# A change to a kernel

A Trainium2 kernel in raw Bass. Each change is traced through the code before it is run; then its result is given, and at the end why.

## The inputs

From the reference program:

~~~python
D_MODEL = 1024
BATCH = 1
SEQ = 512
DEPTH = 1
CHUNK = 64
Q_BLOCK = 2 * CHUNK
MIX_WIDTH = D_MODEL
POOL_WIDTH = MIX_WIDTH // 2
POOL_WINDOWS = (2, 4, 8, 16)
POOL_GROUP = POOL_WIDTH // len(POOL_WINDOWS)
ATTN_WIDTH = MIX_WIDTH - POOL_WIDTH
ATTN_HEADS = 8
HEAD_DIM = ATTN_WIDTH // ATTN_HEADS
IN_WIDTH = POOL_WIDTH + 3 * ATTN_WIDTH + ATTN_HEADS
PEER_HEADS = 8
PEER_KEYS = 128
PEER_EXPERTS = PEER_KEYS * PEER_KEYS
PEER_QUERY = 256
PEER_TOPK = 16
PEER_TOKEN_BLOCK = 128
EPS = 1e-6
kernel_name = "hybrid_pool_fox_peer_block"
_drawn_inputs = setup_inputs
def setup_inputs(seed: int = 0) -> dict:
    key = jax.random.key(seed)
    ks = jax.random.split(key, 16)
    f32 = jnp.float32
    nrm = lambda k, shape, s: jax.random.normal(k, shape, f32) * s
    return {
        "x": jax.random.normal(ks[0], (BATCH, SEQ, D_MODEL), f32),
        "norm1_g": 1.0 + nrm(ks[1], (DEPTH, D_MODEL), 0.02),
        "w_in": nrm(ks[2], (DEPTH, D_MODEL, IN_WIDTH), D_MODEL ** -0.5),
        "b_forget": jax.random.uniform(ks[3], (DEPTH, ATTN_HEADS), f32, 1.0, 4.0),
        "q_norm_g": 1.0 + nrm(ks[4], (DEPTH, ATTN_HEADS, HEAD_DIM), 0.02),
        "k_norm_g": 1.0 + nrm(ks[5], (DEPTH, ATTN_HEADS, HEAD_DIM), 0.02),
        "w_pool": nrm(ks[6], (DEPTH, len(POOL_WINDOWS), POOL_GROUP, POOL_GROUP), POOL_GROUP ** -0.5),
        "pool_scale": 1.0 + nrm(ks[7], (DEPTH, POOL_WIDTH), 0.02),
        "w_out": nrm(ks[8], (DEPTH, MIX_WIDTH, D_MODEL), MIX_WIDTH ** -0.5),
        "norm2_g": 1.0 + nrm(ks[9], (DEPTH, D_MODEL), 0.02),
        "w_query": nrm(ks[10], (DEPTH, D_MODEL, PEER_HEADS * PEER_QUERY), D_MODEL ** -0.5),
        "peer_sub_keys": nrm(ks[11], (DEPTH, 2, PEER_KEYS, PEER_QUERY // 2), (PEER_QUERY // 2) ** -0.5),
        "expert_u": nrm(ks[12], (DEPTH, PEER_EXPERTS, D_MODEL), D_MODEL ** -0.5),
        "expert_v": nrm(ks[13], (DEPTH, PEER_EXPERTS, D_MODEL), PEER_HEADS ** -0.5),
    }
def setup_inputs(seed=0):
    import zlib
    import numpy as np
    out = dict(_drawn_inputs(seed))
    spreads = {}
    factors = {'q_norm_g': 17.762, 'k_norm_g': 17.301, 'pool_scale': 8.341, 'norm2_g': 12.949}
    for name, (base, spread) in spreads.items():
        noise = np.random.default_rng([zlib.crc32(name.encode()), seed]).standard_normal(out[name].shape)
        drawn = base * np.exp(spread * noise) if base else spread * noise
        out[name] = __import__('jax').numpy.asarray(drawn.astype(out[name].dtype))
    for name, factor in factors.items():
        out[name] = (out[name] * factor).astype(out[name].dtype)
    return out
~~~

## The kernel

This version passes the check below. Parts that the changes do not touch are left out, as marked.

~~~python
import concourse.bass as bass
from concourse import mybir
from contextlib import ExitStack
F32 = mybir.dt.float32
F32R = mybir.dt.float32r
U32 = mybir.dt.uint32
BF16 = mybir.dt.bfloat16
ALU = mybir.AluOpType
ACT = mybir.ActivationFunctionType
AX = mybir.AxisListType
P = 128
T = 512
D = 1024
KD = D // P
TB = T // P
HEADS, DH = 8, 64
WINDOWS = (2, 4, 8, 16)
PH = 8
TOPK = 16
NKEY = 128
NCH = 128
PAD = 16
EPS = 1e-6
LOWEST = -3.0e38
VALUES = (0, 1, 2, 3)
F_W = 4
QK_W = tuple(range(5, 13))
POOL_W, OUT_W, EARLY_W = 13, 17, 25
UP_EARLY = 4
NQ = 2 * PH
QUERY_W = EARLY_W + UP_EARLY
UP_W = QUERY_W + NQ
V_W = UP_W + NCH - UP_EARLY
END_W = V_W + NCH
RAW, SPLIT = 3, 4
FIRST = P
DT = T - FIRST
DB = DT // P
ROWS = 8
PICKS = PH * TOPK
GROUP = 4
GROUPS = DT // GROUP
HALF = 64
HALVES = DT // HALF
KEPT = 2
SENT = HALVES - KEPT
HALF_GROUPS = HALF // GROUP
QUAD = 4
QUADS = NCH // QUAD
LOADS = 3
VRAW = 7
UPS_RETR, UPS_SOFT, UPS_GATE = 64, 8, 48
UP_SOFT = UP_EARLY + UPS_RETR
UP_GATE = UP_SOFT + UPS_SOFT
UP_REST = UP_GATE + UPS_GATE
CHUNK_GROUPS = GROUPS // UPS_GATE
DOTS_ROUND = 8
DOTS_RETR = 32
DOTS_WAIT, DOTS_SOFT = 5, 13
DOTS_GATE = DOTS_RETR + DOTS_SOFT
PIECES = 8
C_ID, C_MASK, C_IOTA, C_BLOCK, C_ONES, C_CNT, C_EPS = 0, 128, 256, 384, 512, 640, 704
N_CONST = 705
G1, G2, QG, KG, PS, BF = 0, 8, 16, 20, 24, 28
N_VEC = 29
def program(nc, xT, wst, vecs, consts, w_pool, keysT, uT, u, v, out):
    g_dram = nc.dram_tensor("gates_dram", (SENT, P, NCH, HALF), F32, kind="Internal").ap()
    a_dram = nc.dram_tensor("a_dram", (NCH // 2, P, 2, DT), F32, kind="Internal").ap()
    f_dram = nc.dram_tensor("forget_dram", (HEADS, T), F32, kind="Internal").ap()
    v_rows = v.rearrange("c p n -> (c p) n")
    ctx = ExitStack()
    with ctx:
        def sb(name, shape, dt=F32, where=ctx, side=None):
            return where.enter_context(nc.sbuf_tensor(name, shape, dt, side=side))
        def sem(name):
            return ctx.enter_context(nc.semaphore(name))
        cst = sb("cst", [P, N_CONST])
        vec = sb("vec", [P, N_VEC])
# ... lines 79 to 94 left out
        mixers = ExitStack()
        mh = sb("mh", [P, KD, T], F32R, mixers)
        ml = sb("ml", [P, KD, T], F32R, mixers)
        rinv1 = sb("rinv1", [P, T], where=mixers)
        ev = sb("ev", [P, T], where=mixers)
        root = sb("root", [P, T], where=mixers)
        qn = sb("qn", [P, 4, T], where=mixers)
        kn = sb("kn", [P, 4, T], where=mixers)
        vs = sb("vs", [P, TB, T], where=mixers)
        pr = sb("pr", [P, 2, TB, T], where=mixers)
        pT = sb("pT", [P, 2, 1280], where=mixers)
        nf = sb("nf", [P, 2, T], where=mixers)
        zc = sb("zc", [P, 2, T], where=mixers)
        sq = sb("sq", [P, 4, T], where=mixers)
        pad = sb("pad", [P, 3, PAD + T], where=mixers)
        pm = sb("pm", [P, T], where=mixers)
        newt = sb("newt", [P, T], where=mixers)
        fg = sb("fg", [HEADS, 3, T], where=mixers)
        rcol = sb("rcol", [P, TB], where=mixers)
        rmax = sb("rmax", [P, 2, TB], where=mixers)
        nmax = sb("nmax", [P, 2, TB], where=mixers)
        rsum = sb("rsum", [P, 2, TB], where=mixers)
        rrec = sb("rrec", [P, 2, TB], where=mixers)
        wp = sb("wp", [P, 4, P], where=mixers)
# ... lines 119 to 155 left out
        low = [ctx.enter_context(nc.psum_tensor(f"bank{i}", [P, T], F32)) for i in range(6)]
        wide = ctx.enter_context(nc.psum_tensor("wide", [P, 2 * T], F32))
        bank = low + [wide[:, 0:T], wide[:, T:2 * T]]
        H_BANKS = (0, 3)
        GP = 2
        SS, PV = 2, 3
        S_BANK, PT_BANK = 4, 6
        GATE_BANK, IOTA_BANK = 4, 5
# ... lines 164 to 177 left out
        g_ready, g_hi, g_lo = sem("g_ready"), sem("g_hi"), sem("g_lo")
        col_prod, col_ready = sem("col_prod"), sem("col_ready")
        early_scaled, early_done = sem("early_scaled"), sem("early_done")
        zc_ready, zc_used, v_saved = sem("zc_ready"), sem("zc_used"), sem("v_saved")
        f_taken, f_abs, f_ln, f_done, f_stored = (sem("f_taken"), sem("f_abs"), sem("f_ln"), sem("f_done"),
                                                  sem("f_stored"))
        nf_in = [sem("nf_in0"), sem("nf_in1")]
        s_ready, s_masked, e_ready, p_scaled = sem("s_ready"), sem("s_masked"), sem("e_ready"), sem("p_scaled")
# ... lines 186 to 207 left out
        FREE_BANKS = 2
        def score(h, at=(0, 0, 3, 5)):
            scores = [(k, "score", (h, b)) for b, k in enumerate(at)]
            scales = [(at[min(b + 2, 3)], "scale", (h, b)) for b in range(TB)]
            return scores[:3] + scales[:1] + scores[3:] + scales[1:]
        def head(h, n, *more):
            inner = list(more) + score(h + 1) + [(2, "transpose", (h, 2))]
            return [("transpose", (h, 0), []), ("transpose", (h, 1), []),
                    ("proj", n, sorted(inner, key=lambda item: item[0]))]
        def sums(i):
            return [(2 if i < 2 else 0, "ss", i), (3 if i < 2 else 1, "norm", i)]
        stages = [("norm1", 0, [])] + [("proj", n, []) for n in VALUES] + [("columns", 0, [])]
        stages += [("proj", F_W, []), ("proj", QK_W[0], []), ("proj", QK_W[1], sums(0))]
        stages += [("proj", QK_W[2], sums(1)), ("proj", QK_W[3], score(0, (4, 4, 5, 7)))]
        stages += head(0, QK_W[4], *sums(2)) + [("proj", QK_W[5], sums(3)), ("pv", 0, [])]
        stages += head(1, QK_W[6], *sums(4)) + [("pv", 1, [])]
        stages += head(2, QK_W[7], *sums(5)) + [("pv", 2, [])]
        stages += head(3, POOL_W, *sums(6)) + [("pv", 3, [])]
# ... lines 226 to 233 left out
        def kind(n):
            return ("f" if n == F_W else "v" if n in VALUES else "qk" if n in QK_W else "pool" if n < OUT_W
                    else "out")
        def z_of(n):
            return QK_W.index(n) if n in QK_W else n - POOL_W + len(QK_W)
        def bank_of(n):
            return n % 2
        def taken(n):
            return {"f": (f_taken, 1), "out": (x1_ready, n - OUT_W + 1)}.get(kind(n)) or (zc_ready, z_of(n) + 1)
        BEGUN, LEFT = (4, 5, 6), (0, 1, 2, 3, 7)
        SQ_QK, SQ_OUT = KD, 2 * KD
        BESIDE = (QK_W[4], QK_W[6], QK_W[7], POOL_W, POOL_W + 1, POOL_W + 2, POOL_W + 3)
        PT_AT = ((0, 512), (512, 384), (896, 384))
        KEY_AT = (0, 512, 896, 1152)
        def a_of(j):
            return act_a[:, (j // 2) % 2, j % 2, :]
        def done_up(j):
            return j - UP_EARLY + NQ + 1
        def by_dve(n):
            return n >= V_W and (n - V_W) % QUAD == QUAD - 1
        def lows(n):
            q, c = divmod(n - V_W, QUAD)
            return n + 1 if n < V_W else q + 1 if by_dve(n) else V_W + (QUAD - 1) * q + c + 1
        def raw_of(n):
            s = (n - V_W) % VRAW
            return raw[:, n % RAW, :] if n < V_W else raw[:, (V_W + s) % RAW, :] if s < RAW else xraw[:, s - RAW, :]
        def landed(n):
            c = n - V_W
            return (raw_in[n % RAW], 16 * (n // RAW + 1)) if n < V_W else (v_in[c % VRAW], 16 * (c // VRAW + 1))
        def picks_after(n):
            retr = [j for j in range(DOTS_RETR) if n == UP_W + 16 + j * 4 // 3]
            soft = [DOTS_RETR + i for i in range(DOTS_SOFT) if n == UP_W + UP_SOFT - 5 - UP_EARLY + i]
            gates = [DOTS_GATE + i for i in range(PICKS - DOTS_GATE)
                     if n == UP_W + UP_GATE - 1 - UP_EARLY + 7 * i // 12]
            downs = [PICKS + i for i in range(PICKS) if n == (V_W + i - 2 if i >= ROWS else V_W - 2 + i // 2)]
            return retr + soft + gates + downs
        block = ctx.enter_context(nc.Block())
        @block.sync
        def _(sp):
            def load_x(i):
                sp.dma_start(x[:, 2 * i:2 * i + 2, :], xT[:, 2 * i:2 * i + 2, :]).then_inc(in_x[i], 16)
            def load_quad(q):
                s, chunks = q % LOADS, slice(QUAD * q, QUAD * q + QUAD)
                if q == 0:
                    sp.wait_ge(oh_used, GROUPS)
                    sp.wait_ge(pick_ready, 1)
                    for half in range(2):
                        sp.wait_ge(gp_stored[half], 16 * PIECES * (SENT // 2))
                elif q < LOADS:
                    sp.wait_ge(w_used, V_W)
                else:
                    sp.wait_ge(W_lo, q - LOADS + 1)
                sp.dma_start(gt[s][:, :, :], g_dram[:, :, chunks, :].rearrange("h p c t -> p h (c t)"))\
                  .then_inc(gt_in[s], 16)
                for j in range(2):
                    sp.wait_ge(a_out[j], 16 * (q + 1))
                sp.dma_start(wf[s][:, :, :].rearrange("p (g c) t -> p g (c t)", g=2),
                             a_dram[2 * q:2 * q + 2].rearrange("g p c t -> p g (c t)")).then_inc(at_in[s], 16)
            def weights(n):
                if n < EARLY_W:
                    return wst[n]
                if n < QUERY_W:
                    return uT[n - EARLY_W]
                if n < UP_W:
                    return wst[EARLY_W + n - QUERY_W]
                return uT[UP_EARLY + n - UP_W] if n < V_W else v[n - V_W]
            load_x(0)
            sp.dma_start(cst[:, :], consts).then_inc(in_consts, 16)
            sp.dma_start(vec[:, :], vecs).then_inc(in_consts, 16)
            for n in range(END_W):
                if n == 4:
                    sp.dma_start(wp[:, :, :], w_pool).then_inc(in_pool, 16)
                    sp.dma_start(keys[:, :, :], keysT).then_inc(in_keys, 16)
                c = n - V_W
                for q in range(QUADS):
                    if c == (2, 3, 5)[q] if q < LOADS else c == QUAD * q - 6:
                        load_quad(q)
                if RAW <= c < VRAW:
                    sp.wait_ge(x_free, 1)
                elif c >= VRAW and by_dve(n - VRAW):
                    sp.wait_ge(v_lo, lows(n - VRAW))
                elif c >= VRAW:
                    sp.wait_ge(w_lo, lows(n - VRAW))
                elif n >= RAW:
                    sp.wait_ge(w_lo, lows(n - RAW))
                sp.dma_start(raw_of(n), weights(n)).then_inc(landed(n)[0], 16)
                if n == 0:
                    for i in range(1, 4):
                        load_x(i)
            sp.wait_ge(dve_copied, 1)
            sp.dma_start(out[0], y[:, 0:D]).then_inc(stored, 16)
            for b in range(DB):
                sp.wait_ge(act_copied, b + 1)
                sp.wait_ge(dve_copied, b + 2)
                sp.dma_start(out[1 + b], y[:, (1 + b) * D:(2 + b) * D]).then_inc(stored, 16)
            sp.wait_ge(stored, 16 * TB)
        @block.gpsimd
        def _(pool):
            for n in range(END_W):
                if not by_dve(n):
                    pool.wait_ge(w_hi, n + 1)
                    pool.tensor_tensor(wl[:, n % SPLIT, :], raw_of(n), wh[:, n % SPLIT, :].bitcast(F32),
                                       ALU.subtract).then_inc(w_lo, 1)
                for j in picks_after(n):
                    if j == 0:
                        pool.wait_ge(picks_ready, 1)
                    if j >= PICKS + ROWS:
                        pool.wait_ge(first_added, j - PICKS - ROWS + 1)
                    elif j >= ROWS:
                        pool.wait_ge(dots_done, j - ROWS + 1)
                    k = j % PICKS
                    pool.indirect_dma_start(out=picked[:, j % ROWS, :], out_offset=None, in_=u if j < PICKS else v_rows,
                                            in_offset=bass.IndirectOffsetOnAxis(ap=picks[:, k:k + 1], axis=0))\
                        .then_inc(row_in[j % ROWS], 16)
        @block.scalar
        def _(act):
            split = 0
            def hi_to(last):
                nonlocal split
                while split <= min(last, END_W - 1):
                    n, split = split, split + 1
                    act.wait_ge(*landed(n))
                    if n >= SPLIT:
                        act.wait_ge(w_used, n - SPLIT + 1)
                    act.activation(wh[:, n % SPLIT, :], raw_of(n), ACT.Copy).then_inc(w_hi, 1)
            def square(i, src):
                if i >= 4:
                    act.wait_ge(sq_used, i - 3)
                act.activation(sq[:, i % 4, :], src, ACT.Square).then_inc(sq_ready, 1)
            def forget(h):
                act.dma_start(nf[:, h % 2, :], f_dram[h:h + 1, :].broadcast_to([P, T])).then_inc(nf_in[h % 2], 16)
            act.preload_act_table_set("natural_log_exp_and_others")
            roots = 0
            for what, i in in_turn:
                if what == "norm1":
                    for k in range(KD):
                        act.wait_ge(in_x[k // 2], 16)
                        square(k, x[:, k, :])
                        act.wait_ge(g_ready, k + 1)
                        act.activation(mh[:, k, :], zc[:, k % 2, :], ACT.Copy).then_inc(g_hi, 1)
                        if k in (1, 4, 7):
                            hi_to(k // 3)
                elif what == "proj":
                    n = i
                    if n >= 2 and kind(n) != "qk":
                        hi_to(n + 3)
                    if kind(n) == "f":
                        act.wait_ge(f_abs, 1)
                        act.activation(fg[:, 1, :], fg[:, 1, :], ACT.Exp).then_inc(f_ln, 1)
                        act.wait_ge(f_ln, 1)
                        act.wait_ge(in_consts, 32)
                        act.preload_act_table_set("natural_log")
                        act.activation(fg[:, 1, :], fg[:, 1, :], ACT.Ln, bias=cst[0:HEADS, C_EPS:C_EPS + 1])\
                           .then_inc(f_ln, 1)
                        act.preload_act_table_set("natural_log_exp_and_others")
                    elif kind(n) in ("qk", "pool"):
                        z = z_of(n)
                        act.wait_ge(w_used, n + 1)
                        if z >= 2:
                            act.wait_ge(zc_used, z - 1)
                        elif z == 0:
                            act.wait_ge(g_lo, KD)
                        if kind(n) == "qk":
                            square(SQ_QK + z, bank[bank_of(n)][:, :])
                        act.activation(zc[:, z % 2, :], bank[bank_of(n)][:, :], ACT.Copy).then_inc(zc_ready, 1)
                        if kind(n) == "qk":
                            hi_to(n + 3)
                        if n == QK_W[0]:
                            act.wait_ge(f_done, 1)
                            act.dma_start(f_dram, fg[:, 2, :]).then_inc(f_stored, 16)
                        elif n == QK_W[1]:
                            act.wait_ge(f_stored, 16)
                            for h in range(2):
                                forget(h)
                    elif kind(n) == "out":
                        m = n - OUT_W
                        act.wait_ge(x1_ready, m + 1)
                        square(SQ_OUT + m, x[:, m, :])
                        act.wait_ge(g_ready, KD + m + 1)
                        act.activation(mh[:, m, :], zc[:, m % 2, :], ACT.Copy).then_inc(g_hi, 1)
                elif what == "poolmix":
                    act.wait_ge(pool_prod, i + 1)
                    act.wait_ge(in_consts, 32)
                    act.activation(hh[:, i, :], bank[SS][:, :], ACT.Copy, scale=vec[:, PS + i:PS + i + 1])\
                       .then_inc(pool_hi, 1)
                elif what == "score":
                    h, b = i
                    act.wait_ge(s_masked, TB * h + b + 1)
                    act.activation(pr[:, h % 2, b, 0:(b + 1) * P], pr[:, h % 2, b, 0:(b + 1) * P], ACT.Exp,
                                   bias=nmax[:, h % 2, b:b + 1], accum_out=rsum[:, h % 2, b:b + 1])\
                       .then_inc(e_ready, 1)
                    if b == TB - 1 and h + 2 < HEADS:
                        forget(h + 2)
                elif what == "transpose":
# ... lines 428 to 432 left out
                    act.activation(pT[:, h % 2, at:at + size], bank[PT_BANK + (3 * h + g) % 2][:, 0:size],
                                   ACT.Copy).then_inc(pt_saved, 1)
                    if g == 1 and h < HEADS - 1:
                        hi_to(BESIDE[h] + 3)
                elif what == "pv":
                    rows = slice(DH * (i % 2), DH * (i % 2) + DH)
                    act.wait_ge(pv_ready, i + 1)
                    act.activation(hh[rows, 4 + i // 2, :], bank[PV][rows, :], ACT.Copy).then_inc(att_hi, 1)
                if what == "norm1":
                    hi_to(SPLIT - 1)
                if what in ("norm1", "ss", "norm2"):
                    act.wait_ge(var_ready, roots + 1)
                    act.activation(root[:, :], bank[SS][:, :], ACT.Ln).then_inc(ln_ready, 1)
                    act.wait_ge(ln_ready, roots + 1)
                    act.activation(root[:, :], root[:, :], ACT.Exp, scale=-0.5).then_inc(root_ready, 1)
# ... lines 448 to 471 left out
            def save_scores(k):
                act.wait_ge(sc_prod, k + 1)
                act.activation(sc[:, k, :, :].rearrange("p b k -> p (b k)"), bank[S_BANK + k % 2][:, :], ACT.Copy)\
                   .then_inc(sc_saved, 1)
# ... lines 476 to 485 left out
            def up(j):
                n = UP_W + j - UP_EARLY
                if j % 2 == 0:
                    act.wait_ge(a_out[(j // 2) % 2], 16 * (j // 4))
                act.wait_ge(w_used, n + 1)
                act.activation(a_of(j), bank[n % 2][:, 0:DT], ACT.Gelu).then_inc(out_done, 1)
                hi_to(n + SPLIT)
                if j % 2:
                    act.wait_ge(out_done, done_up(j))
                    act.dma_start(a_dram[j // 2], act_a[:, (j // 2) % 2, :, :]).then_inc(a_out[(j // 2) % 2], 16)
# ... lines 496 to 526 left out
            def weights_hi(q):
                if q >= 2:
                    act.wait_ge(w_used, V_W + QUAD * (q - 1))
                act.wait_ge(wf_ready, 2 * (q + 1))
                act.activation(Wh[q % 2][:, :, :], wf[q % LOADS][:, :, :], ACT.Copy).then_inc(W_hi, 1)
# ... lines 532 to 543 left out
        def _(pe):
            def three(dst, ah, al, bh, bl, start, stop):
                pe.matmul(dst, ah, bh, start=start, stop=False)
                pe.matmul(dst, ah, bl, start=False, stop=False)
                return pe.matmul(dst, al, bh, start=False, stop=stop)
            def project(dst, s, right_h, right_l, between=None, order=range(KD), at=slice(0, T), first=0, last=KD - 1):
                for k in order:
                    if between is not None:
                        between(k)
                    done = three(dst, wh[:, s, k * P:(k + 1) * P], wl[:, s, k * P:(k + 1) * P],
                                 right_h[:, k, at], right_l[:, k, at], k == first, k == last)
                if order[-1] == last:
                    done.then_inc(w_used, 1)
            def sum_square(i, weights, start, stop):
                pe.wait_ge(sq_ready, i + 1)
                pe.matmul(bank[SS][:, :], weights, sq[:, i % 4, :], start=start, stop=stop).then_inc(sq_used, 1)
            def sum_all(used):
                pe.wait_ge(sq_used, used)
                pe.matmul(bank[SS][:, :], ones, newt[:, :], start=True, stop=True).then_inc(ss_done, 1)
            pe.wait_ge(in_consts, 32)
            last_in_bank = {}
            def free_bank(n):
                if bank_of(n) in last_in_bank:
                    pe.wait_ge(*taken(last_in_bank[bank_of(n)]))
                last_in_bank[bank_of(n)] = n
            def run(what, i, inner):
# ... lines 570 to 594 left out
                    def between(k):
                        if n == OUT_W and k < 4:
                            pe.wait_ge(pool_lo, k + 1)
                        elif n == OUT_W:
                            pe.wait_ge(att_lo, 2 * (k - 4) + 2)
                        for at, w, j in inner:
                            if at == k:
                                run(w, j, [])
# ... lines 603 to 605 left out
                elif what == "begin":
                    pe.wait_ge(w_lo, i + 1)
                    free_bank(i)
                    project(bank[bank_of(i)][:, :], i % SPLIT, hh, hl,
                            lambda k: pe.wait_ge(att_lo, 2 * (k - 4) + 2), BEGUN, first=BEGUN[0])
                elif what == "ss":
                    pe.wait_ge(col_ready, 2)
                    if i:
                        pe.wait_ge(zc_used, i)
                    sum_square(SQ_QK + i, block_ones, True, True)
                elif what == "poolmix":
                    pe.wait_ge(zc_used, 9 + i)
                    if i:
                        pe.wait_ge(pool_lo, i)
                    else:
                        pe.wait_ge(in_pool, 16)
                    pe.matmul(bank[SS][:, :], wp[:, i, :], pm[:, :], start=True, stop=True).then_inc(pool_prod, 1)
                elif what == "score":
                    h, b = i
                    c, m = h // 2, TB * h + b
                    rows = slice(DH * (h % 2), DH * (h % 2) + DH)
                    pe.wait_ge(zc_used, 2 * c + 2)
                    if m >= 2:
                        pe.wait_ge(s_masked, m - 1)
                    else:
                        pe.wait_ge(v_saved, TB)
                    pe.matmul(bank[S_BANK + m % 2][:, 0:(b + 1) * P], qn[rows, c, b * P:(b + 1) * P],
                              kn[rows, c, 0:(b + 1) * P], start=True, stop=True).then_inc(s_ready, 1)
                elif what == "transpose":
                    h, g = i
                    pieces = ([(0, b) for b in range(4)], [(1, b) for b in range(1, 4)], [(2, 2), (2, 3), (3, 3)])[g]
# ... lines 637 to 656 left out
                    def first_early(k):
                        if k == KD - 3:
                            sum_all(3 * KD)
                        pe.wait_ge(g_lo, KD + k + 1)
# ... lines 661 to 669 left out
            def scores(k):
                pe.wait_ge(out_done, k + 1)
                pe.wait_ge(early_done, UP_EARLY)
                if k >= 2:
                    pe.wait_ge(sc_saved, k - 1)
                for b in range(TB):
                    last = pe.matmul(bank[S_BANK + k % 2][:, b * P:(b + 1) * P], qh[:, k % 2, b * P:(b + 1) * P],
                                     keys[:, k % 2, :], start=True, stop=True)
                last.then_inc(sc_prod, 1)
# ... lines 679 to 695 left out
            def up(n, static, between=None):
                pe.wait_ge(w_lo, n + 1)
                pe.wait_ge(out_done, n - (QUERY_W + 1))
                project(bank[static % 2][:, 0:DT], static % SPLIT, hh, hl, between, at=slice(FIRST, T))
            def ups_of(first, count):
                static = UP_W + first - UP_EARLY
                with pe.Fori(0, count // SPLIT) as it:
                    for i in range(SPLIT):
                        up(it * SPLIT + (static + i), static + i)
                for n in range(static + count - count % SPLIT, static + count):
                    up(n, n)
            def turn(a):
                for b in range(DB):
                    last = pe.transpose(bank[S_BANK + a % 2][:, b * P:(b + 1) * P],
                                        sel[:, a, 1 + b, :, :].rearrange("p h k -> p (h k)"), ident)
                last.then_inc(tr_ready, 1)
            def turn_gates(k):
                if k == KD - 1:
                    pe.wait_ge(tr_saved, 1)
                    turn(2)
# ... lines 716 to 724 left out
                    def frames(k):
                        if k % 4 != 2:
                            return
                        of = CHUNK_GROUPS * i + k // 4
                        group = it * (CHUNK_GROUPS * SPLIT) + of
                        pe.wait_ge(oh_ready, group + 1)
                        pe.wait_ge(gp_used, group + 1)
                        for t in range(GROUP):
                            last = pe.matmul(bank[GP + of % 2][:, t * P:(t + 1) * P], oh[:, of % 2, 1, t, :],
                                             oh[:, of % 2, 0, t, :], start=True, stop=True)
                        last.then_inc(oh_used, 1)
# ... lines 736 to 738 left out
            def residual(b, done):
                for half in range(2):
                    for kk in range(4):
                        last = pe.matmul(bank[done + half][:, kk * P:(kk + 1) * P], x[:, 4 * half + kk, b * P:(b + 1) * P],
                                         ident, start=(kk == 0), stop=(b == 0 and kk == 3))
                return last
# ... lines 745 to 776 left out
        def _(dve):
            count = 0
            def lo_part(i, k, hi_done, lo_done, high, low, whole):
                dve.wait_ge(hi_done, i + 1)
                dve.tensor_tensor(low[:, k, :], whole, high[:, k, :].bitcast(F32), ALU.subtract)\
                   .then_inc(lo_done, 1)
            def step(instruction):
                nonlocal count
                count += 1
                instruction.then_inc(dve_done, 1)
            def fence():
                dve.wait_ge(dve_done, count)
            for i in range(3):
                step(dve.memset(pad[:, i, 0:PAD], 0.0))
            dve.wait_ge(in_consts, 32)
            step(dve.tensor_scalar(vec[:, G1:G1 + 2 * KD], vec[:, G1:G1 + 2 * KD], D ** 0.5, None, ALU.mult))
            step(dve.tensor_scalar(vec[:, KG:KG + 4], vec[:, KG:KG + 4], DH ** 0.5, None, ALU.mult))
            fence()
            roots = 0
            def add_square(k, i):
                if k:
                    dve.wait_ge(sq_ready, i + 1)
                if k == 1:
                    dve.tensor_tensor(bank[SS][:, :], sq[:, (i - 1) % 4, :], sq[:, i % 4, :], ALU.add).then_inc(sq_used, 2)
                elif k:
                    dve.wait_ge(sq_used, i)
                    dve.tensor_tensor(newt[:, :] if k == KD - 1 else bank[SS][:, :], bank[SS][:, :], sq[:, i % 4, :],
                                      ALU.add).then_inc(sq_used, 1)
            def times_gain(i, g, high, low):
                k = i % KD
                if i % KD >= 2:
                    dve.wait_ge(g_lo, i - 1)
                dve.tensor_scalar(zc[:, k % 2, :], x[:, k, :], vec[:, g + k:g + k + 1], None, ALU.mult)\
                   .then_inc(g_ready, 1)
                add_square(k, k if i < KD else SQ_OUT + k)
                lo_part(i, k, g_hi, g_lo, high, low, zc[:, k % 2, :])
            for what, i in in_turn:
# ... lines 814 to 817 left out
                if what in ("norm1", "ss", "norm2"):
                    dve.wait_ge(*{"norm1": (ss_done, 1), "ss": (sq_used, SQ_QK + i + 1), "norm2": (ss_done, 2)}[what])
                    fence()
                    if what == "ss":
                        dve.tensor_tensor(bank[SS][:, :], bank[SS][:, :], ev[:, :], ALU.add).then_inc(var_ready, 1)
                    else:
                        if what == "norm1":
                            step(dve.tensor_scalar(ev[:, :], bank[SS][:, :], D * EPS, DH * EPS, ALU.add, ALU.mult))
                            fence()
                        dve.tensor_scalar(bank[SS][:, :], bank[SS][:, :], D * EPS, None, ALU.add).then_inc(var_ready, 1)
                if what in ("norm1", "norm", "norm2"):
                    dve.wait_ge(root_squared, roots + 1)
# ... lines 830 to 837 left out
                    dve.sem_inc(col_ready, 1)
                if what == "norm":
                    n, c = i, i // 2
                    dst, g = (qn, QG) if i % 2 == 0 else (kn, KG)
                    dve.scalar_tensor_tensor(dst[:, c, :], zc[:, n % 2, :], vec[:, g + c:g + c + 1], bank[SS][:, :],
                                             ALU.mult, ALU.mult).then_inc(zc_used, 1)
                    dve.wait_ge(zc_used, i + 1)
                elif what == "norm2":
                    for k in range(KD):
                        if k >= 2:
# ... lines 848 to 850 left out
                        dve.scalar_tensor_tensor(bank[H_BANKS[k % 2]][:, :], x[:, k, :], vec[:, G2 + k:G2 + k + 1], bank[SS][:, :],
                                                 ALU.mult, ALU.mult).then_inc(h_ready, 1)
                        if k:
                            lo_part(k - 1, k - 1, h_hi, h_lo, hh, hl, bank[H_BANKS[(k - 1) % 2]][:, :])
# ... lines 855 to 863 left out
                elif what == "proj":
                    n, kd = i, kind(i)
                    if kd == "f":
                        dve.wait_ge(w_used, F_W + 1)
                        dve.tensor_tensor(fg[:, 0, :], bank[bank_of(n)][0:HEADS, :], rinv1[0:HEADS, :], ALU.mult)\
                           .then_inc(f_taken, 1)
                        dve.wait_ge(f_taken, 1)
                        step(dve.tensor_scalar(fg[:, 0, :], fg[:, 0, :], vec[0:HEADS, BF:BF + 1], None, ALU.add))
                        fence()
                        dve.scalar_tensor_tensor(fg[:, 1, :], fg[:, 0, :], -1.0, fg[:, 0, :], ALU.mult, ALU.min)\
                           .then_inc(f_abs, 1)
                        dve.wait_ge(f_ln, 2)
                        step(dve.scalar_tensor_tensor(fg[:, 0, :], fg[:, 0, :], 0.0, fg[:, 1, :],
                                                      ALU.min, ALU.subtract))
                        fence()
                        step(dve.tensor_scalar(fg[:, 0, :], fg[:, 0, :], -1.0, None, ALU.mult))
                        fence()
                        dve.tensor_tensor_scan(fg[:, 2, :], fg[:, 0, :], fg[:, 1, :], 0.0, ALU.add, ALU.bypass)\
                           .then_inc(f_done, 1)
                    elif kd == "out":
                        m = n - OUT_W
# ... lines 885 to 887 left out
                        if m == 0:
                            dve.wait_ge(zc_used, 12)
                        dve.wait_ge(x1_ready, m + 1)
                        times_gain(KD + m, G2, mh, ml)
# ... lines 892 to 899 left out
                elif what == "mean":
# ... lines 901 to 921 left out
                    dve.tensor_tensor(pm[:, 0:PAD], pm[:, 0:PAD], pad[:, 0, PAD:2 * PAD], ALU.subtract)\
                       .then_inc(zc_used, 1)
                elif what == "poolmix":
                    dve.wait_ge(pool_hi, i + 1)
                    dve.scalar_tensor_tensor(hl[:, i, :], bank[SS][:, :], vec[:, PS + i:PS + i + 1],
                                             hh[:, i, :].bitcast(F32), ALU.mult, ALU.subtract).then_inc(pool_lo, 1)
                elif what == "score":
                    h, b = i
                    s = bank[S_BANK + (TB * h + b) % 2]
                    size = (b + 1) * P
                    if b == 0:
                        dve.wait_ge(nf_in[h % 2], 16 * (h // 2 + 1))
                        if h >= 2:
                            dve.wait_ge(pt_ready, 3 * (h - 1))
                    dve.wait_ge(s_ready, TB * h + b + 1)
                    step(dve.tensor_tensor(s[:, b * P:size], s[:, b * P:size], mask, ALU.add))
                    fence()
                    step(dve.tensor_tensor_reduce(pr[:, h % 2, b, 0:size], s[:, 0:size], nf[:, h % 2, 0:size],
                                                  1.0, LOWEST, ALU.add, ALU.max, rmax[:, h % 2, b:b + 1]))
                    fence()
                    dve.tensor_scalar(nmax[:, h % 2, b:b + 1], rmax[:, h % 2, b:b + 1], -1.0, None, ALU.mult)\
                       .then_inc(s_masked, 1)
                elif what == "scale":
                    h, b = i
# ... lines 946 to 949 left out
                    dve.tensor_scalar(pr[:, h % 2, b, 0:size], pr[:, h % 2, b, 0:size], rrec[:, h % 2, b:b + 1],
                                      None, ALU.mult).then_inc(p_scaled, 1)
                elif what == "pv":
                    rows = slice(DH * (i % 2), DH * (i % 2) + DH)
                    dve.wait_ge(att_hi, i + 1)
                    dve.tensor_tensor(hl[rows, 4 + i // 2, :], bank[PV][rows, :],
                                      hh[rows, 4 + i // 2, :].bitcast(F32), ALU.subtract).then_inc(att_lo, 1)
            def dot(j):
                if j == 0:
                    dve.wait_ge(rows_t_ready, 1)
                dve.wait_ge(row_in[j % ROWS], 16 * (j // ROWS + 1))
                if j:
                    dve.wait_ge(dots_done, j)
                dve.scalar_tensor_tensor(junk[:, :], picked[:, j % ROWS, :], 1.0, wide[:, :], ALU.mult, ALU.mult,
                                         accum_out=pick_a[:, j:j + 1]).then_inc(dots_done, 1)
            def retrieve(b, hg, dots):
                heads = slice(4 * hg, 4 * hg + 4)
# ... lines 967 to 1077 left out
            def add_row(i):
                j = PICKS + i
                dve.wait_ge(row_in[j % ROWS], 16 * (j // ROWS + 1))
                if i:
                    dve.wait_ge(first_added, i)
                else:
                    dve.wait_ge(pick_ready, 1)
                    dve.wait_ge(first_init, 1)
                dve.scalar_tensor_tensor(wide[:, :], picked[:, j % ROWS, :], pick_a[:, i:i + 1], wide[:, :],
                                         ALU.mult, ALU.add).then_inc(first_added, 1)
            def split_lo(c):
                n = V_W + c
                dve.wait_ge(w_hi, n + 1)
                dve.tensor_tensor(wl[:, n % SPLIT, :], raw_of(n), wh[:, n % SPLIT, :].bitcast(F32), ALU.subtract)\
                   .then_inc(v_lo, 1)
            def product(q, halves):
                s = q % LOADS
                of = wf[s][:, :, halves[0] * HALF:halves[1] * HALF].rearrange("p c (h t) -> p c h t", t=HALF)
                if halves[0] < SENT:
                    dve.wait_ge(gt_in[s], 16 * (q // LOADS + 1))
                    dve.wait_ge(at_in[s], 16 * (q // LOADS + 1))
                    gates_of = gt[s][:, :, :].rearrange("p h (c t) -> p c h t", c=QUAD)
                else:
                    gates_of = gbuf[:, :, QUAD * q:QUAD * q + QUAD, :].rearrange("p h c t -> p c h t")
                dve.tensor_tensor(of, gates_of, of, ALU.mult).then_inc(wf_ready, 1)
            def weights_lo(q):
                dve.wait_ge(wf_ready, 2 * (q + 1))
                dve.wait_ge(W_hi, q + 1)
                dve.tensor_tensor(Wl[q % 2][:, :, :], wf[q % LOADS][:, :, :], Wh[q % 2][:, :, :].bitcast(F32),
                                  ALU.subtract).then_inc(W_lo, 1)
# ... lines 1108 to 1131 left out
_OUT = "out_dram"
def _constants(np):
    c = np.zeros((P, N_CONST), np.float32)
    p = np.arange(P)
    c[:, C_ID:C_ID + P] = np.eye(P)
    c[:, C_MASK:C_MASK + P] = np.where(p[None, :] <= p[:, None], 0.0, -1.0e30)
    c[:, C_IOTA:C_IOTA + P] = p[None, :]
    c[:, C_BLOCK:C_BLOCK + P] = p[:, None] // DH == p[None, :] // DH
    c[:, C_ONES:C_ONES + P] = 1.0
    for g, w in enumerate(WINDOWS):
        c[:, C_CNT + PAD * g:C_CNT + PAD * (g + 1)] = 1.0 / np.minimum(np.arange(PAD) + 1, w)
    c[:, C_EPS] = 1.0
    return c
def kernel(x, norm1_g, w_in, b_forget, q_norm_g, k_norm_g, w_pool, pool_scale, w_out,
# ... lines 1146 to 1152 left out
    def column_chunks(w):
        n = w.shape[1] // P
        return w.reshape(KD, P, n, P).transpose(2, 1, 0, 3).reshape(n, P, KD * P)
# ... lines 1156 to 1179 left out
    aps = [nc.dram_tensor(n, v.shape, mybir.dt.from_np(v.dtype), kind="ExternalInput").ap() for n, v in ins.items()]
    aps.append(nc.dram_tensor(_OUT, (TB, P, D), F32, kind="ExternalOutput").ap())
# ... lines 1182 to 1185 left out
~~~

## The check

Each version is built for the chip and then run in the instruction-level simulator with its race detector on. The run must end, and the outputs must be finite and agree with the reference within bounds. A version can fail by a data race, a semaphore race, a deadlock, NaN or inf, wrong values, a read of memory that it has not written, or a refusal by the build. The simulator fills memory that was never written with NaN and refuses most reads of bytes that still belong to an earlier tile.

## Change 1, to the kernel above

~~~diff
--- before.py
+++ after.py
@@ -98,21 +98,21 @@
         rinv1 = sb("rinv1", [P, T], where=mixers)
         ev = sb("ev", [P, T], where=mixers)
         root = sb("root", [P, T], where=mixers)
-        qn = sb("qn", [P, 4, T], where=mixers)
-        kn = sb("kn", [P, 4, T], where=mixers)
+        q2 = sb("q2", [P, 2, 2, T], F32R, mixers)
+        kh = sb("kh", [P, 2, 2, T], F32R, mixers)
+        kl = sb("kl", [P, 2, 2, T], F32R, mixers)
         vs = sb("vs", [P, TB, T], where=mixers)
         pr = sb("pr", [P, 2, TB, T], where=mixers)
         pT = sb("pT", [P, 2, 1280], where=mixers)
+        fg = [pT[0:HEADS, 0, 0:T], pT[0:HEADS, 0, T:2 * T], pT[0:HEADS, 1, 0:T]]
         nf = sb("nf", [P, 2, T], where=mixers)
         zc = sb("zc", [P, 2, T], where=mixers)
         sq = sb("sq", [P, 4, T], where=mixers)
         pad = sb("pad", [P, 3, PAD + T], where=mixers)
         pm = sb("pm", [P, T], where=mixers)
         newt = sb("newt", [P, T], where=mixers)
-        fg = sb("fg", [HEADS, 3, T], where=mixers)
         rcol = sb("rcol", [P, TB], where=mixers)
-        rmax = sb("rmax", [P, 2, TB], where=mixers)
-        nmax = sb("nmax", [P, 2, TB], where=mixers)
+        rmin = sb("rmin", [P, 2, TB], where=mixers)
         rsum = sb("rsum", [P, 2, TB], where=mixers)
         rrec = sb("rrec", [P, 2, TB], where=mixers)
         wp = sb("wp", [P, 4, P], where=mixers)
@@ -178,6 +178,7 @@
         g_ready, g_hi, g_lo = sem("g_ready"), sem("g_hi"), sem("g_lo")
         col_prod, col_ready = sem("col_prod"), sem("col_ready")
         early_scaled, early_done = sem("early_scaled"), sem("early_done")
+        qk_hi, qk_lo, kl_zeroed = sem("qk_hi"), sem("qk_lo"), sem("kl_zeroed")
         zc_ready, zc_used, v_saved = sem("zc_ready"), sem("zc_used"), sem("v_saved")
         f_taken, f_abs, f_ln, f_done, f_stored = (sem("f_taken"), sem("f_abs"), sem("f_ln"), sem("f_done"),
                                                   sem("f_stored"))
@@ -215,11 +216,12 @@
             return [("transpose", (h, 0), []), ("transpose", (h, 1), []),
                     ("proj", n, sorted(inner, key=lambda item: item[0]))]
         def sums(i):
-            return [(2 if i < 2 else 0, "ss", i), (3 if i < 2 else 1, "norm", i)]
+            return [(2 if i < 2 else 0, "ss", i), (3 if i < 2 else 1, "norm", i), (6 if i < 2 else 7, "lo", i)]
         stages = [("norm1", 0, [])] + [("proj", n, []) for n in VALUES] + [("columns", 0, [])]
         stages += [("proj", F_W, []), ("proj", QK_W[0], []), ("proj", QK_W[1], sums(0))]
-        stages += [("proj", QK_W[2], sums(1)), ("proj", QK_W[3], score(0, (4, 4, 5, 7)))]
-        stages += head(0, QK_W[4], *sums(2)) + [("proj", QK_W[5], sums(3)), ("pv", 0, [])]
+        stages += [("proj", QK_W[2], sums(1)), ("proj", QK_W[3], [])]
+        stages += [("proj", QK_W[4], sorted(sums(2) + score(0), key=lambda item: item[0]))]
+        stages += head(0, QK_W[5], *sums(3)) + [("pv", 0, [])]
         stages += head(1, QK_W[6], *sums(4)) + [("pv", 1, [])]
         stages += head(2, QK_W[7], *sums(5)) + [("pv", 2, [])]
         stages += head(3, POOL_W, *sums(6)) + [("pv", 3, [])]
@@ -242,9 +244,12 @@
             return {"f": (f_taken, 1), "out": (x1_ready, n - OUT_W + 1)}.get(kind(n)) or (zc_ready, z_of(n) + 1)
         BEGUN, LEFT = (4, 5, 6), (0, 1, 2, 3, 7)
         SQ_QK, SQ_OUT = KD, 2 * KD
-        BESIDE = (QK_W[4], QK_W[6], QK_W[7], POOL_W, POOL_W + 1, POOL_W + 2, POOL_W + 3)
+        BESIDE = (QK_W[5], QK_W[6], QK_W[7], POOL_W, POOL_W + 1, POOL_W + 2, POOL_W + 3)
         PT_AT = ((0, 512), (512, 384), (896, 384))
         KEY_AT = (0, 512, 896, 1152)
+        def halves_hi(i):
+            return 6 * (i // 2) + (2 if i % 2 == 0 else 6)
+        LOWER, UPPER = slice(0, DH), slice(DH, P)
         def a_of(j):
             return act_a[:, (j // 2) % 2, j % 2, :]
         def done_up(j):
@@ -329,6 +334,8 @@
             sp.wait_ge(stored, 16 * TB)
         @block.gpsimd
         def _(pool):
+            pool.memset(kl[UPPER, :, 0, :], 0.0).then_inc(kl_zeroed, 1)
+            pool.memset(kl[LOWER, :, 1, :], 0.0).then_inc(kl_zeroed, 1)
             for n in range(END_W):
                 if not by_dve(n):
                     pool.wait_ge(w_hi, n + 1)
@@ -379,11 +386,11 @@
                         hi_to(n + 3)
                     if kind(n) == "f":
                         act.wait_ge(f_abs, 1)
-                        act.activation(fg[:, 1, :], fg[:, 1, :], ACT.Exp).then_inc(f_ln, 1)
+                        act.activation(fg[1], fg[1], ACT.Exp).then_inc(f_ln, 1)
                         act.wait_ge(f_ln, 1)
                         act.wait_ge(in_consts, 32)
                         act.preload_act_table_set("natural_log")
-                        act.activation(fg[:, 1, :], fg[:, 1, :], ACT.Ln, bias=cst[0:HEADS, C_EPS:C_EPS + 1])\
+                        act.activation(fg[1], fg[1], ACT.Ln, bias=cst[0:HEADS, C_EPS:C_EPS + 1])\
                            .then_inc(f_ln, 1)
                         act.preload_act_table_set("natural_log_exp_and_others")
                     elif kind(n) in ("qk", "pool"):
@@ -400,7 +407,7 @@
                             hi_to(n + 3)
                         if n == QK_W[0]:
                             act.wait_ge(f_done, 1)
-                            act.dma_start(f_dram, fg[:, 2, :]).then_inc(f_stored, 16)
+                            act.dma_start(f_dram, fg[2]).then_inc(f_stored, 16)
                         elif n == QK_W[1]:
                             act.wait_ge(f_stored, 16)
                             for h in range(2):
@@ -411,6 +418,15 @@
                         square(SQ_OUT + m, x[:, m, :])
                         act.wait_ge(g_ready, KD + m + 1)
                         act.activation(mh[:, m, :], zc[:, m % 2, :], ACT.Copy).then_inc(g_hi, 1)
+                elif what == "norm":
+                    c = (i // 2) % 2
+                    act.wait_ge(zc_used, i + 1)
+                    for o, rows in enumerate((LOWER, UPPER)):
+                        if i % 2 == 0:
+                            act.activation(q2[rows, c, o, :], bank[SS][rows, :], ACT.Copy).then_inc(qk_hi, 1)
+                        else:
+                            for copy in (LOWER, UPPER):
+                                act.activation(kh[copy, c, o, :], bank[SS][rows, :], ACT.Copy).then_inc(qk_hi, 1)
                 elif what == "poolmix":
                     act.wait_ge(pool_prod, i + 1)
                     act.wait_ge(in_consts, 32)
@@ -420,7 +436,7 @@
                     h, b = i
                     act.wait_ge(s_masked, TB * h + b + 1)
                     act.activation(pr[:, h % 2, b, 0:(b + 1) * P], pr[:, h % 2, b, 0:(b + 1) * P], ACT.Exp,
-                                   bias=nmax[:, h % 2, b:b + 1], accum_out=rsum[:, h % 2, b:b + 1])\
+                                   bias=rmin[:, h % 2, b:b + 1], scale=-1.0, accum_out=rsum[:, h % 2, b:b + 1])\
                        .then_inc(e_ready, 1)
                     if b == TB - 1 and h + 2 < HEADS:
                         forget(h + 2)
@@ -611,7 +627,7 @@
                 elif what == "ss":
                     pe.wait_ge(col_ready, 2)
                     if i:
-                        pe.wait_ge(zc_used, i)
+                        pe.wait_ge(qk_lo, 2 * i)
                     sum_square(SQ_QK + i, block_ones, True, True)
                 elif what == "poolmix":
                     pe.wait_ge(zc_used, 9 + i)
@@ -619,18 +635,21 @@
                         pe.wait_ge(pool_lo, i)
                     else:
                         pe.wait_ge(in_pool, 16)
+                        pe.wait_ge(qk_lo, 2 * len(QK_W))
                     pe.matmul(bank[SS][:, :], wp[:, i, :], pm[:, :], start=True, stop=True).then_inc(pool_prod, 1)
                 elif what == "score":
                     h, b = i
                     c, m = h // 2, TB * h + b
-                    rows = slice(DH * (h % 2), DH * (h % 2) + DH)
-                    pe.wait_ge(zc_used, 2 * c + 2)
+                    pe.wait_ge(qk_lo, 2 * (2 * c + 2))
                     if m >= 2:
                         pe.wait_ge(s_masked, m - 1)
                     else:
                         pe.wait_ge(v_saved, TB)
-                    pe.matmul(bank[S_BANK + m % 2][:, 0:(b + 1) * P], qn[rows, c, b * P:(b + 1) * P],
-                              kn[rows, c, 0:(b + 1) * P], start=True, stop=True).then_inc(s_ready, 1)
+                        pe.wait_ge(kl_zeroed, 2)
+                    scored, stacked = bank[S_BANK + m % 2][:, 0:(b + 1) * P], q2[:, c % 2, h % 2, b * P:(b + 1) * P]
+                    pe.matmul(scored, stacked, kh[:, c % 2, h % 2, 0:(b + 1) * P], start=True, stop=False)
+                    pe.matmul(scored, stacked, kl[:, c % 2, h % 2, 0:(b + 1) * P], start=False, stop=True)\
+                      .then_inc(s_ready, 1)
                 elif what == "transpose":
                     h, g = i
                     pieces = ([(0, b) for b in range(4)], [(1, b) for b in range(1, 4)], [(2, 2), (2, 3), (3, 3)])[g]
@@ -790,7 +809,7 @@
                 step(dve.memset(pad[:, i, 0:PAD], 0.0))
             dve.wait_ge(in_consts, 32)
             step(dve.tensor_scalar(vec[:, G1:G1 + 2 * KD], vec[:, G1:G1 + 2 * KD], D ** 0.5, None, ALU.mult))
-            step(dve.tensor_scalar(vec[:, KG:KG + 4], vec[:, KG:KG + 4], DH ** 0.5, None, ALU.mult))
+            step(dve.tensor_scalar(vec[:, KG:KG + 4], vec[:, KG:KG + 4], -(DH ** 0.5), None, ALU.mult))
             fence()
             roots = 0
             def add_square(k, i):
@@ -838,10 +857,16 @@
                     dve.sem_inc(col_ready, 1)
                 if what == "norm":
                     n, c = i, i // 2
-                    dst, g = (qn, QG) if i % 2 == 0 else (kn, KG)
-                    dve.scalar_tensor_tensor(dst[:, c, :], zc[:, n % 2, :], vec[:, g + c:g + c + 1], bank[SS][:, :],
+                    g = QG if i % 2 == 0 else KG
+                    dve.scalar_tensor_tensor(bank[SS][:, :], zc[:, n % 2, :], vec[:, g + c:g + c + 1], bank[SS][:, :],
                                              ALU.mult, ALU.mult).then_inc(zc_used, 1)
-                    dve.wait_ge(zc_used, i + 1)
+                elif what == "lo":
+                    c = (i // 2) % 2
+                    dve.wait_ge(qk_hi, halves_hi(i))
+                    for o, (rows, other) in enumerate(((LOWER, UPPER), (UPPER, LOWER))):
+                        high, low = (q2[rows, c, o, :], q2[other, c, o, :]) if i % 2 == 0 else \
+                            (kh[rows, c, o, :], kl[rows, c, o, :])
+                        dve.tensor_tensor(low, bank[SS][rows, :], high.bitcast(F32), ALU.subtract).then_inc(qk_lo, 1)
                 elif what == "norm2":
                     for k in range(KD):
                         if k >= 2:
@@ -865,20 +890,18 @@
                     n, kd = i, kind(i)
                     if kd == "f":
                         dve.wait_ge(w_used, F_W + 1)
-                        dve.tensor_tensor(fg[:, 0, :], bank[bank_of(n)][0:HEADS, :], rinv1[0:HEADS, :], ALU.mult)\
+                        dve.tensor_tensor(fg[0], bank[bank_of(n)][0:HEADS, :], rinv1[0:HEADS, :], ALU.mult)\
                            .then_inc(f_taken, 1)
                         dve.wait_ge(f_taken, 1)
-                        step(dve.tensor_scalar(fg[:, 0, :], fg[:, 0, :], vec[0:HEADS, BF:BF + 1], None, ALU.add))
+                        step(dve.tensor_scalar(fg[0], fg[0], vec[0:HEADS, BF:BF + 1], None, ALU.add))
                         fence()
-                        dve.scalar_tensor_tensor(fg[:, 1, :], fg[:, 0, :], -1.0, fg[:, 0, :], ALU.mult, ALU.min)\
+                        dve.scalar_tensor_tensor(fg[1], fg[0], -1.0, fg[0], ALU.mult, ALU.min)\
                            .then_inc(f_abs, 1)
                         dve.wait_ge(f_ln, 2)
-                        step(dve.scalar_tensor_tensor(fg[:, 0, :], fg[:, 0, :], 0.0, fg[:, 1, :],
+                        step(dve.scalar_tensor_tensor(fg[0], fg[0], 0.0, fg[1],
                                                       ALU.min, ALU.subtract))
                         fence()
-                        step(dve.tensor_scalar(fg[:, 0, :], fg[:, 0, :], -1.0, None, ALU.mult))
-                        fence()
-                        dve.tensor_tensor_scan(fg[:, 2, :], fg[:, 0, :], fg[:, 1, :], 0.0, ALU.add, ALU.bypass)\
+                        dve.tensor_tensor_scan(fg[2], fg[0], fg[1], 0.0, ALU.add, ALU.bypass)\
                            .then_inc(f_done, 1)
                     elif kd == "out":
                         m = n - OUT_W
@@ -936,10 +959,8 @@
                     dve.wait_ge(s_ready, TB * h + b + 1)
                     step(dve.tensor_tensor(s[:, b * P:size], s[:, b * P:size], mask, ALU.add))
                     fence()
-                    step(dve.tensor_tensor_reduce(pr[:, h % 2, b, 0:size], s[:, 0:size], nf[:, h % 2, 0:size],
-                                                  1.0, LOWEST, ALU.add, ALU.max, rmax[:, h % 2, b:b + 1]))
-                    fence()
-                    dve.tensor_scalar(nmax[:, h % 2, b:b + 1], rmax[:, h % 2, b:b + 1], -1.0, None, ALU.mult)\
+                    dve.tensor_tensor_reduce(pr[:, h % 2, b, 0:size], s[:, 0:size], nf[:, h % 2, 0:size],
+                                             1.0, -LOWEST, ALU.add, ALU.min, rmin[:, h % 2, b:b + 1])\
                        .then_inc(s_masked, 1)
                 elif what == "scale":
                     h, b = i
@@ -1134,7 +1155,7 @@
     c = np.zeros((P, N_CONST), np.float32)
     p = np.arange(P)
     c[:, C_ID:C_ID + P] = np.eye(P)
-    c[:, C_MASK:C_MASK + P] = np.where(p[None, :] <= p[:, None], 0.0, -1.0e30)
+    c[:, C_MASK:C_MASK + P] = np.where(p[None, :] <= p[:, None], 0.0, 1.0e30)
     c[:, C_IOTA:C_IOTA + P] = p[None, :]
     c[:, C_BLOCK:C_BLOCK + P] = p[:, None] // DH == p[None, :] // DH
     c[:, C_ONES:C_ONES + P] = 1.0
~~~

### Trace

1. Hunks in order.
 - Allocations: `qn`, `kn`, `fg`, `rmax`, `nmax` go. F32R `q2`, `kh`, `kl` of `[P, 2, 2, T]` and `rmin` come. `fg` becomes three views of `pT`.
 - New semaphores `qk_hi`, `qk_lo`, `kl_zeroed`.
 - Stages: `sums` gains a "lo" item. `score(0)` moves from QK_W[3] to QK_W[4]. `sums(3)` joins `head(0, QK_W[5], ...)`. `BESIDE[0]` becomes QK_W[5].
 - Helpers `halves_hi`, `LOWER`, `UPPER`.
 - Pool: two memsets of `kl`.
 - Scalar: forget gate by `fg[k]`; new "norm" branch; Exp takes `rmin` with `scale=-1.0`.
 - PE: "ss" waits `qk_lo`, poolmix 0 waits 16, and a score is two matmuls.
 - Vector: KG sign, in-place norm, "lo", one sign step removed, min reduction.
 - Host constant: mask is +1e30.

2. Space. Removed: 8192 + 8192 (`qn`, `kn`), 6144 (`fg`), 64 (`rmax`, `nmax`). Added: 3 × 8192 = 24576 and 32. Growth is 2016 bytes per partition. The other allocations are partly left out, so the total cannot be formed; the growth is small.

3. Does the sign algebra hold? KG is multiplied by -8, so PSUM holds -(q·k). The forget gate gives `fg[0]` = min(z,0) - ln(1+exp(-|z|)), the log gate. Without the -1 step, the scan gives L rather than -L. The score buffer is then -(q·k) + L_j, the negated logit. The mask adds 1e30, the minimum starts at `-LOWEST` = 3e38, and the Exp computes exp(-s + min s) = exp(logit - max). Masked entries give exp(-1e30) = 0. All four flips agree. The closing line is `bias=rmin[:, h % 2, b:b + 1], scale=-1.0`.

4. Does removing one `step` and `fence` expose the scan? The step that writes `fg[0]` by `ALU.min, ALU.subtract` is still followed by `fence()`, then the scan reads `fg[0]`. The read is ordered.

5. Is `rmin` ready when `s_masked` rises? The reduce itself now carries the increment, and both outputs belong to that instruction. Scalar reads `pr` and `rmin` after `s_masked >= TB*h+b+1`. Reuse of the `rmin` slot at h+2 follows `wait_ge(pt_ready, 3*(h-1))`, hence the transposes of the older head, whose operands came after its Exp. The mask add is still fenced before the reduce.

6. Can `fg` in `pT` collide with transposed probabilities? The views are rows 0..7, columns 0..511 and 512..1023 of slot 0, and 0..511 of slot 1, all inside 1280. Vector's last use is the scan, `f_done`. Scalar waits `f_done`, stores `fg[2]`, then waits `f_stored` 16 at QK_W[1]. Scalar itself writes transposed probabilities into `pT` only from `head(0)` on, later in its queue. The views are written under `fg` before each read.

7. Who fills each byte of the score operands? Take c=0.
 - For i=0, Scalar writes `q2[0:64,0,0]` and `q2[64:128,0,1]`, two `qk_hi`.
 - "lo" waits `halves_hi(0)` = 2 and writes the low parts to `q2[64:128,0,0]` and `q2[0:64,0,1]`.
 - For i=1, four Scalar copies fill both halves of `kh` for o=0 and o=1. "lo" waits 6, then writes `kl[0:64,0,0]` and `kl[64:128,0,1]`.
 - Pool zeroes exactly `kl[64:128,:,0]` and `kl[0:64,:,1]`, and nothing overwrites them. PE waits `kl_zeroed` 2.
 
 The 128-row contraction gives qh·kh + ql·kh, and the second matmul adds qh·kl. That is the three-term product. Counts onward are 8, 12, 14, 18, 20, 24, which match 6*(i//2) plus 2 or 6.

8. Are the operands legal? The cross-half copies start at partitions 0 and 64; input and output starts differ. "lo" takes one PSUM input and one SBUF input on the same rows, so the rule that a Vector instruction takes at most one PSUM tensor input (the Trainium skill, "PSUM") holds, and no two SBUF inputs differ in quadrant. Pool touches only SBUF `kl`. Whether a memset of an F32R tile is refused, the Trainium skill does not say; zero is exact in any rounding. F32R outputs from Copy and subtract already feed `wh` and `wl`.

9. Is bank SS (2) safe between norm and lo? Vector's norm writes it in place and raises `zc_used`; Scalar waits `zc_used >= i+1` before reading; Vector's "lo" waits all of that norm's `qk_hi`. The removed `dve.wait_ge(zc_used, i + 1)` is thus replaced by a chain through Scalar. PE's next write waits `qk_lo >= 2*i`: for i=1, 2; for i=4, 8; for i=7, 14. Poolmix 0 waits 16, all eight "lo" pairs. Scalar and Vector never read the bank together, which answers the collision warning for bank × quadrant.

10. Does the two-slot reuse overwrite operands in use? Slot 0 is rewritten for c=2: i=4 in `head(1)`, i=5 in `head(2)`. The last reader of c=0 is `score(1)` in `head(0)`. PE issues "ss" 4 afterwards, and matmuls complete in program order (the Trainium skill, "TensorE: Matmul & The Clock Gate"). The chain `sq_used`, `var_ready`, root, `zc_used` then precedes Scalar's write. Slot 1 is rewritten by i=6 in `head(3)` after `score(3)` in `head(2)`. The placing of `sums(7)` is left out; its readers wait `qk_lo` 16, and a later stage than `head(3)` is also after `score(3)`.

11. Does the new order deadlock? Sorted inner work of QK_W[4] is: ss 2, score 0/0, score 0/1, norm 2, score 0/2, scale 0, score 0/3, scales 1..3, lo 2. Score 0/0 needs `qk_lo` 4, supplied by lo 1 at position 6 of QK_W[2]. Score 0/2 needs `s_masked` 1, from the item two earlier. Norm 2 on Scalar and Vector stands before score 0/2 on both. "ss" 3 in QK_W[5] needs 6, from lo 2. Score(2) in `head(1)` needs 8, from lo 3 in `head(0)`. Score(4) in `head(3)` needs 12, from lo 5 in `head(2)`. `zc` for z=4 waits `zc_used` 3, norm 2 in the same stage; z=5 waits 4, norm 3. The exact flattening into `in_turn` is left out; the printed inner items already needed to come before their projection.

12. Weight prefetch: at transpose (0,1), `hi_to(QK_W[5] + 3)` needs `w_used >= QK_W[5]`, which the finished projection of QK_W[4] meets. PE does not need QK_W[5] done to reach that transpose. The queue advances.

13. Balance. No printed line produces a race, a wait without supply or an unwritten byte. The riskiest new access is "lo" reading bank SS in place of a saved `qn`/`kn`; `pe.wait_ge(qk_lo, 2 * i)` and `dve.wait_ge(qk_hi, halves_hi(i))` close it. Residual risks are the F32R memset and the total space. The forecast is a pass.

Verdict before the run: it passes the check (chance of passing: 80 in 100).

### Result

The version was refused by the build.

~~~text
AssertionError: memset: ap has dtype dt.float32r, which MEMSET cannot write (the compiler back end fails NEFF generation with NCC_IXCG864, an ISA check); memset a float32 bitcast of the access pattern instead, ap.bitcast(dt.float32), which fills it with the constant's float32 bits (a float32r matmul truncates the low 12 mantissa bits of whatever the tile holds)
  line 1203, in kernel: program(nc, *aps)
  line 335, in program: @block.gpsimd
  line 337, in _: pool.memset(kl[UPPER, :, 0, :], 0.0).then_inc(kl_zeroed, 1)
~~~

## Trying a fix

The message says that MEMSET cannot write dt.float32r, and its line 337 is the first of the two Pool memsets that change 1 added, on `kl[UPPER, :, 0, :]`. The change allocates `kl` as F32R, so the access pattern carries that dtype into the instruction. Steps 8 and 13 left this open as a risk. The build stopped before line 338, where `kl[LOWER, :, 1, :]` has the same fault. The only other printed memset fills `pad`, which is float32. A repair has to write the same zeros through a float32 view. `kl` itself must stay F32R for the second score matmul and the "lo" subtraction, so the bitcast belongs on both memsets. Zero has no mantissa bits for the F32R read to truncate.

~~~diff
--- before.py
+++ after.py
@@ -335,6 +335,6 @@
         @block.gpsimd
         def _(pool):
-            pool.memset(kl[UPPER, :, 0, :], 0.0).then_inc(kl_zeroed, 1)
-            pool.memset(kl[LOWER, :, 1, :], 0.0).then_inc(kl_zeroed, 1)
+            pool.memset(kl[UPPER, :, 0, :].bitcast(F32), 0.0).then_inc(kl_zeroed, 1)
+            pool.memset(kl[LOWER, :, 1, :].bitcast(F32), 0.0).then_inc(kl_zeroed, 1)
             for n in range(END_W):
                 if not by_dve(n):
~~~

Both memsets now present float32, the form the message asks for, and both element types are four bytes, so the same bytes are zeroed. `kl_zeroed` still reaches 2, and no allocation or semaphore count changes. The refusal came while the program was being built, so a later build check, a race or a wrong count could still be hidden behind it. The traced chains over bank SS and the two operand slots hold, which favours a pass. Chance of passing: 84 in 100.

The patched version failed with a data race.

~~~text
RaceCondition: Serialization hazard (Pool instruction with Q7 core 0 writing SBUF partitions 64-79 then Pool instruction with Q7 core 4 writing SBUF partitions 64-79): the earlier instruction is Pool instruction #5 and engine Pool is only synchronized with Pool instructions through #4 when the current instruction issues; two Q7 cores both reading, or both writing, the same 16 SBUF partitions at the same time can corrupt data and hang the Pool engine (seen on trn2 hardware). Make the Pool engine wait for the earlier instruction's completion before it issues the current one.
Earlier instruction:
I-828 :  PL Memset out=[dt.float32@kl_set+131072:[[2048, 64], [1024, 2], [1, 512]]] mode=Const constant=0  update:S[kl_zeroed]++1
Current instruction:
[cut]
~~~

### A second try, on top of the first

The run shows that the dtype fault is gone and that a second fault, hidden by it, now shows. The earlier instruction I-828 is the memset of `kl[UPPER, :, 0, :]`: its offset 131072 is 64 rows of 2048 elements. Q7 cores are counted from an operand's start partition, so core 0 writes 64-79. The current instruction is cut. The memset of `kl[LOWER, :, 1, :]` covers partitions 0 to 63 with cores 0 to 3, so it cannot be the one. The next printed Pool compute instruction is the subtraction into `wl`, which starts at partition 0 and gives 64-79 to core 4. Its `w_hi` wait comes from Scalar and orders no memset. A repair needs a Pool wait on `kl_zeroed` before the loop. It must be 2 to cover both memsets.

~~~diff
--- before.py
+++ after.py
@@ -337,4 +337,5 @@
             pool.memset(kl[UPPER, :, 0, :].bitcast(F32), 0.0).then_inc(kl_zeroed, 1)
             pool.memset(kl[LOWER, :, 1, :].bitcast(F32), 0.0).then_inc(kl_zeroed, 1)
+            pool.wait_ge(kl_zeroed, 2)
             for n in range(END_W):
                 if not by_dve(n):
~~~

Both increments are issued before the wait, so it is always met, and PE's wait for 2 is unchanged. The two memsets touch disjoint halves with cores 0 to 3 and need nothing between them. All later printed Pool compute starts at partition 0, so the core mapping then stays the same. What remains is a hidden fault later in the run, in the score operands or the bank SS chain, or in the numerical bounds. Chance of passing: 85 in 100.

The patched version passed the check.

The run confirms the repair as a whole, in the simulator and not on a chip. The bitcasts cure the dtype refusal and the wait cures the overlap of Q7 cores; the tries ran them in that order, and the wait was never run without the bitcasts. "It must be 2" holds for a wait that is to cover both memsets. Only the memset that starts at partition 64 has cores that differ from the subtraction's, so by the rule in the message a wait for 1 between the two memsets would also do; that was not run. Pool gives up starting its first subtraction while either memset runs, and change 1 is kept whole.

## Why change 1 failed

Two rules decide the case, and both come from the messages. MEMSET cannot write a float32r destination. Two Pool compute instructions must not have different Q7 cores both reading, or both writing, the same 16 partitions at once, and the cores are counted from an operand's start partition. The Trainium skill, "GPSIMD Engine Reference", adds that consecutive Pool instructions are no barrier between cores.

Before the change, the printed Pool code held no memset, and its one compute instruction always started at partition 0, so each core kept its own partitions. The printed memset of `pad` on Vector wrote a float32 tile.

On a chip. The build refuses this version, so no program exists and nothing reaches a chip.

The trace in hindsight. Step 8 reached the right place and asked whether a memset of an F32R tile is refused. It then let the exactness of zero answer a question about operand dtype, and supported F32R outputs by `wh` and `wl`, which are written by `activation` and `tensor_tensor`, not by a memset. Step 13 carried it only as a residual risk.

The printed code gave a warning but not the rule: `kl` is F32R, and the one memset printed before the change writes F32. No printed line says that a memset cannot write float32r.

The second fault was missed. Step 7 checked which bytes Pool zeroes and that PE waits for them, but not which core writes them, nor what Pool runs next. Step 13 then found no race in the printed lines. The start at partition 64 in `kl[UPPER, :, 0, :]`, followed by a subtraction that starts at 0, was the sign. The patched version waits for both memsets in between.

In step 11 the `s_masked` 1 that score 0/2 needs comes from score 0/0, which stands three items earlier in the step's own list, not two; the wait is still supplied.

To carry over. When a change adds a memset, check the dtype of the destination tile and not only whether the constant is exact: the builder refuses a float32r destination, and a float32 bitcast of it is accepted. When it runs on Pool, compare its start partition with that of the output of every Pool compute instruction that can still run beside it, not only the next one: where the two differ and the written partitions overlap, Pool has to wait for the earlier one to complete before it issues the later one. Here the instruction right after the first memset was harmless, and the one after that was not.
